# A change to a kernel

A Trainium2 kernel in raw Bass. Each change is traced through the code before it is run; then its result is given, and at the end why.

## The inputs

From the reference program:

~~~python
D_MODEL = 1024
BATCH = 1
SEQ = 256
DEPTH = 2
D_MIX = D_MODEL
POOL_WIDTH = D_MIX // 4
POOL_WINDOWS = (2, 4, 8, 16)
POOL_GROUP = POOL_WIDTH // len(POOL_WINDOWS)
QK_NOPE = 128
QK_ROPE = 64
V_HEAD = 128
ATTN_WIDTH = D_MIX - POOL_WIDTH
N_HEADS = ATTN_WIDTH // V_HEAD
Q_LORA = 384
KV_LORA = 256
IN_WIDTH = POOL_WIDTH + Q_LORA + KV_LORA + QK_ROPE
ROPE_THETA = 10000.0
Q_BLOCK = 128
N_EXPERTS = 64
TOP_K = 8
N_GROUPS = 8
TOPK_GROUPS = 4
D_EXPERT = D_MODEL // 4
ROUTED_SCALE = 2.5
DISPATCH_BLOCK = 256
DEEPNORM_ALPHA = (2.0 * DEPTH) ** 0.25
DEEPNORM_BETA = (8.0 * DEPTH) ** -0.25
LN_EPS = 1e-5
RMS_EPS = 1e-6
kernel_name = "hybrid_pool_mla_moe_deepnorm_adaln"
_drawn_inputs = setup_inputs
def setup_inputs(seed: int = 0) -> dict:
    key = jax.random.key(seed)
    ks = jax.random.split(key, 26)
    L, D, E, F = DEPTH, D_MODEL, N_EXPERTS, D_EXPERT
    def nrm(k, shape, scale):
        return jax.random.normal(k, shape, jnp.float32) * scale
    return {
        "x": nrm(ks[0], (BATCH, SEQ, D), 1.0),
        "c": nrm(ks[1], (BATCH, D), 1.0),
        "positions": (jnp.arange(SEQ, dtype=jnp.int32)[None, :]
                      + jax.random.randint(ks[2], (BATCH, 1), 0, 4096, dtype=jnp.int32)),
        "w_ada": nrm(ks[3], (L, D, 6 * D), D ** -0.5),
        "b_ada": nrm(ks[4], (L, 6 * D), 0.01),
        "w_in": nrm(ks[5], (L, D, IN_WIDTH), D ** -0.5),
        "q_norm_g": 1.0 + nrm(ks[6], (L, Q_LORA), 0.01),
        "kv_norm_g": 1.0 + nrm(ks[7], (L, KV_LORA), 0.01),
        "w_uq": nrm(ks[8], (L, Q_LORA, N_HEADS * (QK_NOPE + QK_ROPE)), Q_LORA ** -0.5),
        "w_ukv": nrm(ks[9], (L, KV_LORA, N_HEADS * (QK_NOPE + V_HEAD)), KV_LORA ** -0.5),
        "w_pool": nrm(ks[10], (L, len(POOL_WINDOWS), POOL_GROUP, POOL_GROUP), POOL_GROUP ** -0.5),
        "pool_scale": 1.0 + nrm(ks[11], (L, POOL_WIDTH), 0.1),
        "w_out": nrm(ks[12], (L, D_MIX, D), DEEPNORM_BETA * D_MIX ** -0.5),
        "ln1_g": 1.0 + nrm(ks[13], (L, D), 0.01),
        "ln1_b": nrm(ks[14], (L, D), 0.01),
        "w_router": nrm(ks[15], (L, D, E), D ** -0.5),
        "router_bias": nrm(ks[16], (L, E), 0.01),
        "w_exp_gate": nrm(ks[17], (L, E, D, F), D ** -0.5),
        "w_exp_up": nrm(ks[18], (L, E, D, F), D ** -0.5),
        "w_exp_down": nrm(ks[19], (L, E, F, D), DEEPNORM_BETA * F ** -0.5),
        "w_sh_gate": nrm(ks[20], (L, D, F), D ** -0.5),
        "w_sh_up": nrm(ks[21], (L, D, F), D ** -0.5),
        "w_sh_down": nrm(ks[22], (L, F, D), DEEPNORM_BETA * F ** -0.5),
        "ln2_g": 1.0 + nrm(ks[23], (L, D), 0.01),
        "ln2_b": nrm(ks[24], (L, D), 0.01),
    }
def setup_inputs(seed=0):
    import zlib
    import numpy as np
    out = dict(_drawn_inputs(seed))
    spreads = {}
    factors = {'q_norm_g': 7.072, 'kv_norm_g': 4.11}
    for name, (base, spread) in spreads.items():
        noise = np.random.default_rng([zlib.crc32(name.encode()), seed]).standard_normal(out[name].shape)
        drawn = base * np.exp(spread * noise) if base else spread * noise
        out[name] = __import__('jax').numpy.asarray(drawn.astype(out[name].dtype))
    for name, factor in factors.items():
        out[name] = (out[name] * factor).astype(out[name].dtype)
    return out
~~~

## The kernel

This version passes the check below. Parts that the changes do not touch are left out, as marked.

~~~python
from contextlib import ExitStack
import numpy as np
import concourse.bass as bass
from concourse import mybir
P = 128
F32 = mybir.dt.float32
F32R = mybir.dt.float32r
I32 = mybir.dt.int32
ALU = mybir.AluOpType
ACT = mybir.ActivationFunctionType
AX_X = mybir.AxisListType.X
NT = 2
T = NT * P
D = 1024
KT = D // P
# ... lines 16 to 19 left out
QL, KVL, ROPE, NOPE, VH = 384, 256, 64, 128, 128
# ... lines 21 to 26 left out
F = 256
FT = F // P
# ... lines 29 to 39 left out
ALPHA = (2.0 * L) ** 0.25
LN_EPS, RMS_EPS = 1e-5, 1e-6
ROUTED = 2.5
SCALE = float(QW) ** -0.5
NEG = -1e30
ADA_W = 2048
ADA_BUFS = 4
ADA_JOBS = ((None, 0, 8), (None, 16, 24))
CHUNKS = 4
CHUNK_W = 2 * D // CHUNKS
# ... lines 50 to 60 left out
C_ONE = C_UP + P
# ... lines 62 to 70 left out
C_SEL = C_STEP + T // QUAD_UNIT
C_SEL4 = C_SEL + 1
C_N = C_SEL4 + 4
def shape_constants():
# ... lines 75 to 109 left out
    first = band[:, :P, :].transpose(1, 0, 2).reshape(P, -1)
    second = band[:, P:, P:].transpose(1, 0, 2).reshape(P, -1)
    return c, np.ascontiguousarray(np.concatenate([first, second], axis=1).astype(np.float32))
def decoder_trunk(nc, x, c, positions, w_ada, b_ada, w_in, q_norm_g, kv_norm_g, w_uq, w_ukv, w_pool,
                  pool_scale, w_out, ln1_g, ln1_b, w_router, router_bias, w_exp_gate, w_exp_up,
                  w_exp_down, w_sh_gate, w_sh_up, w_sh_down, ln2_g, ln2_b, consts_dram, band_dram, out):
    mod_dram = nc.dram_tensor("mod_rows", (L, 6 * D), F32, kind="Internal").ap()
    ds = bass.ds
    with ExitStack() as ctx:
# ... lines 119 to 128 left out
        w2 = sb("w2", W2_W)
# ... lines 130 to 142 left out
        acc0 = sb("acc0", ADA_W)
# ... lines 144 to 152 left out
        wout3 = w1[:, 0:KT * D].rearrange("p (k n) -> p k n", k=KT)
        uq3 = w2[:, 0:3 * H * QW].rearrange("p (k n) -> p k n", k=3)
        ukv3 = ring[:, ADA_BUFS * ADA_W:ADA_BUFS * ADA_W + 2 * H * 256].rearrange("p (k n) -> p k n", k=2)
# ... lines 156 to 160 left out
        ones = const[:, C_ONE:C_ONE + P]
        freq = const[:, C_FREQ:C_FREQ + HALF]
        one_of_32 = const[:, C_SEL:C_SEL + 1]
        one_of_4 = const[:, C_SEL4:C_SEL4 + 4]
        g2_col, b2_col = colk[:, 0:KT], colk[:, KT:2 * KT]
        slot_at = [(ring, k * SLOT_W) for k in range(RING)] + [(flex, 0), (w1, 2 * NT * D)]
        def part_w(s, first, n):
            tensor, base = slot_at[s]
            return tensor[:, base + first:base + first + n]
# ... lines 170 to 173 left out
        def down_w(s):
            return part_w(s, 2 * KT * F, KT * F).rearrange("p (k d) -> p k d", k=FT)
        c32v = c32[:, :].rearrange("p (k n) -> p k n", k=KT)
        ada_at = [ring[:, i * ADA_W:(i + 1) * ADA_W] for i in range(3)] + [w1[:, 4 * ADA_W:5 * ADA_W]]
        ada = [a.rearrange("p (g n) -> p g n", g=4) for a in ada_at]
        next_at = [ring[:, i * ADA_W:(i + 1) * ADA_W] for i in range(6)] + [w1[:, 4 * ADA_W:5 * ADA_W], flex[:, 0:ADA_W]]
        next_p0 = [a.rearrange("p (g n) -> p g n", g=4) for a in next_at]
        def p0_chunk(c):
            base = c * P0_W if c < 3 else 2 * SLOT_W + NT * INW
            return ring[:, base:base + P0_W].rearrange("p (k h n) -> p k h n", k=KT, h=2)
# ... lines 184 to 214 left out
        hTb = moe(KT * P).rearrange("p (k n) -> p k n", k=KT)
        ST = scat[:, 0:T]
        y_hi, y_lo = scat[:, T:T + D], scat[:, T + D:T + 2 * D]
        S = scat[:, T + 2 * D:].rearrange("p (j n) -> p j n", j=NT)
# ... lines 219 to 222 left out
        midT = moe(FT * P).rearrange("p (k n) -> p k n", k=FT)
# ... lines 224 to 226 left out
        G2 = nc.alloc_sbuf_tensor_at("G2", [P, 2 * NT * E], F32R, offset=ghl_at)[:, :].rearrange("p (s j e) -> p s j e", s=2, j=NT)
        TW = 8 + P
        turn_by = (idg[:, 8:8 + TW], idg[:, 0:TW])
        slot_gates = [idg[:, a:a + 8].rearrange("p (s g) -> p s g", s=2) for a in (8 + P, 0)]
        Rc = moe(NT * 4).rearrange("p (j g) -> p j g", j=NT)
        gslot = moe(1)
        shmid = hTb[:, 0:4, :].rearrange("p k n -> p (k n)").rearrange("p (k t) -> p k t", k=FT)
        rbias = moe(E)
        assert mt[0] <= W2_W, mt
        shsil = temp[:, 1536:2048]
        def rt(i, n=NT * E):
            return temp[:, i:i + n]
        score = rt(0).rearrange("p (j e) -> p j e", j=NT)
# ... lines 240 to 245 left out
        G = rt(256).rearrange("p (j e) -> p j e", j=NT)
# ... lines 247 to 285 left out
        ps = ctx.enter_context(nc.psum_tensor("ps", [P, 8, 512], F32))
        acc3 = ps[:, 0:4, :].rearrange("p (j h) n -> p j h n", j=NT)
        MOD_BANK = (None, 6, 7)
# ... lines 289 to 292 left out
        names = """consts_in x_in c_in pos_in eps_set cT_done c32_ready bias1_in bias2_in mod_val_ready acc0_zeroed acc0_bias_in
        mod1_summed p0_done p0_evicted p0_columns cols2_in modl_ready mod_written n2_ready rope_ready layer_ready
# ... lines 295 to 297 left out
        pv_done pv_ready wout_in mix_done rows1_in rows2_in ln_stats ln_std cols_in t_ready h2A_ready h2D_ready
# ... lines 299 to 302 left out
        out_done ang_ready hi_ready place_ready order_done rc_ready ident_ready gates_split hi_copied hx_ready G_ready
        gT_done dve_link waits_passed dist_ready""".split()
        s = {n: sem(n) for n in names}
        ada_landed = [sem(f"ada_landed{i}") for i in range(ADA_BUFS)]
        ada_used = [sem(f"ada_used{i}") for i in range(ADA_BUFS)]
        p0_landed = [sem(f"p0_landed{i}") for i in range(CHUNKS * 2)]
        win_landed = [sem(f"win_landed{i}") for i in range(CHUNKS)]
        gu_landed = [[sem(f"gu_landed{half}_{i}") for i in range(SLOTS // 2)] for half in range(2)]
        down_landed = [sem(f"down_landed{i}") for i in range(SLOTS // 2)]
        def passed(eng):
            eng.sem_inc(s["waits_passed"], 1)
# ... lines 314 to 321 left out
        def start_counts(eng, counts="", twice="", ones=()):
# ... lines 323 to 326 left out
            for one in ones:
                eng.sem_inc(one, 1)
        @block.sync
        def _(sp):
# ... lines 331 to 334 left out
            def ada_tiles(l, part, kts):
                for kt in kts:
                    n = ADA_JOBS[l][part] + kt
                    sp.wait_ge(ada_used[n % ADA_BUFS], n // ADA_BUFS + 1)
                    src = w_ada[ds(l, 1), kt * P:(kt + 1) * P, part * ADA_W:(part + 1) * ADA_W]
                    sp.dma_start(ada[n % ADA_BUFS], src.rearrange("a p (g n) -> p (a g) n", g=4)).then_inc(ada_landed[n % ADA_BUFS], 16)
            def ada_bias(l, part):
                src = b_ada[ds(l, 1), part * ADA_W:(part + 1) * ADA_W]
                for g in range(4):
                    sp.dma_start(mod_bias[part][32 * g:32 * g + 32, :],
                                 src[:, g * 512:(g + 1) * 512].to_broadcast([32, 512])).then_inc(s[f"bias{part}_in"], 16)
            def store_mod(l, part):
                sp.wait_ge(s["mod_val_ready"], l * 2 + part)
                dst = mod_dram[ds(l, 1), part * ADA_W:(part + 1) * ADA_W].rearrange("a (g n) -> (a g) n", g=4)
                sp.dma_start(dst, mod_val[part][0:P:32, :]).then_inc(s["mod_written"], 16)
                sp.wait_ge(s["mod_written"], (l * 2 + part) * 16)
            def lay(w, l):
                return w[ds(l, 1)]
            def load_gate_up(l, half, slots, experts):
                dst, w = ((gate_w, w_exp_gate), (up_w, w_exp_up))[half]
                for slot, e in zip(slots, experts):
                    src = w[ds(l, 1), ds(e, 1)].rearrange("a b (p k) f -> p (a b k) f", k=KT)
                    sp.dma_start(dst(slot), src).then_inc(gu_landed[half][slot // 2], 16)
            def load_down(l, slots, experts):
                for slot, e in zip(slots, experts):
                    sp.dma_start(down_w(slot), w_exp_down[ds(l, 1), ds(e, 1)].rearrange("a b (p k) d -> p (a b k) d", k=FT)).then_inc(down_landed[slot // 2], 16)
            def row(dst, src, sm_):
                sp.dma_start(dst, src.to_broadcast([P, D])).then_inc(sm_, 16)
            def load_w_in(l, first, end, piece):
                src = lay(w_in, l).rearrange("a (k p) n -> p (a k) n", p=P)
                sp.dma_start(win3[:, first:end, :], src[:, first:end, :]).then_inc(win_landed[piece], 16)
            def vectors(l):
                sp.dma_start(colv[:, 0:3], lay(q_norm_g, l).rearrange("a (k p) -> p (a k)", p=P)).then_inc(s["vec_in"], 16)
                sp.dma_start(colv[:, 3:5], lay(kv_norm_g, l).rearrange("a (k p) -> p (a k)", p=P)).then_inc(s["vec_in"], 16)
                sp.dma_start(colv[:, 5:7], lay(pool_scale, l).rearrange("a (k p) -> p (a k)", p=P)).then_inc(s["vec_in"], 16)
# ... lines 370 to 372 left out
            def load_uq(l):
                sp.dma_start(uq3, lay(w_uq, l).rearrange("a (k p) n -> p (a k) n", p=P)).then_inc(s["uq_in"], 16)
            def load_ukv(l):
                sp.dma_start(ukv3, lay(w_ukv, l).rearrange("a (k p) n -> p (a k) n", p=P)).then_inc(s["ukv_in"], 16)
            sp.wait_ge(s["acc0_zeroed"], 1)
            for h in range(2):
                sp.dma_start(acc0[0:1, :].rearrange("a (c h n) -> a c h n", c=CHUNKS, h=2)[:, :, h, :],
                             b_ada[0:1, h * D:(h + 1) * D].rearrange("a (c n) -> a c n", c=CHUNKS)).then_inc(s["acc0_bias_in"], 16)
            sp.wait_ge(s["table_ready"], 1)
            for l in range(L):
                def mod_row(dst, m, sm_):
                    row(dst, mod_dram[ds(l, 1), m * D:(m + 1) * D], sm_)
                if l == 0:
                    for ck in range(CHUNKS):
                        if ck == CHUNKS - 1:
                            load_w_in(0, 2 * ck, 2 * ck + 2, ck)
                        for half in range(2):
                            kts = slice(half * KT // 2, (half + 1) * KT // 2)
                            for h in range(2):
                                first = h * D + ck * CHUNK_W // 2
                                src = w_ada[0:1, :, first:first + CHUNK_W // 2].rearrange("a (k p) n -> p (a k) n", p=P)
                                sp.dma_start(p0_chunk(ck)[:, kts, h, :], src[:, kts, :]).then_inc(p0_landed[2 * ck + half], 16)
                        if ck < CHUNKS - 1:
# ... lines 396 to 400 left out
                    sp.wait_ge(s["p0_done"], 3)
                    load_ukv(0)
# ... lines 403 to 410 stand in the diff
                    passed(sp)
                    def next_tiles(kts):
                        for kt in kts:
# ... lines 414 to 421 stand in the diff
                    passed(sp)
                    next_tiles((2, 4, 5, 6))
                    load_w_in(1, 5, 8, 3)
                    sp.wait_ge(s["gath_done"], (used + 1) * 2)
                    passed(sp)
# ... lines 427 to 432 stand in the diff
                    load_pool(1)
                    sp.wait_ge(s["p0_done"], CHUNKS + 1)
                    load_ukv(1)
                    ada_tiles(1, 1, (0, 1, 2, 3))
# ... lines 437 to 447 stand in the diff
                for half in range(2):
                    load_gate_up(l, half, (1,), (1,))
                load_down(l, (1,), (1,))
                ada_tiles(l, 2, (6, 7))
# ... lines 452 to 457 left out
                mod_row(g_row, 2, s["rows1_in"])
                for dst, src in ((g1_col, lay(ln1_g, l)), (b1_col, lay(ln1_b, l)),
# ... lines 460 to 465 stand in the diff
                sp.dma_start(down_w(3), lay(w_sh_down, l).rearrange("a (k p) d -> p (a k) d", p=P)).then_inc(s["sh_landed"], 16)
                for half in range(2):
# ... lines 468 to 471 left out
                row(lng_row, lay(ln2_g, l), s["rows2_in"])
                row(lnb_row, lay(ln2_b, l), s["rows2_in"])
# ... lines 474 to 512 left out
        def _(pe):
            mm = nc.tensor.matmul
            tr = nc.tensor.transpose
            start_counts(pe, "gate_done gu_done midT_done ST_done scat_done", "gath_done gT_done down_done",
                         [s["sh_free"], *ada_used])
# ... lines 518 to 520 left out
            pe.wait_ge(s["c32_ready"], 1)
            def keep_busy(bank, n, width=512):
                for _ in range(n):
                    mm(ps[:, bank, 0:width], ident, steady[:, 0:width], start=True, stop=True)
            def modulation(l, part, kts):
                for kt in kts:
                    n = ADA_JOBS[l][part] + kt
                    pe.wait_ge(ada_landed[n % ADA_BUFS], (n // ADA_BUFS + 1) * 16)
                    passed(pe)
                    for g in range(4):
                        last = mm(ps[32 * g:32 * g + 32, MOD_BANK[part], :], c32v[:, kt, :], ada[n % ADA_BUFS][:, g, :],
                                  start=kt == 0, stop=kt == KT - 1)
                    last.then_inc(ada_used[n % ADA_BUFS], 1)
            def project_in(kt, j, first, end):
                for half in range(2):
                    last = mm(ps[:, 2 * j + half, 0:HW], xT3[:, kt, j * P:(j + 1) * P],
                              win3[:, kt, half * HW:(half + 1) * HW], start=first, stop=end)
                if end:
                    last.then_inc(s["proj_done"], 1)
            loads = [0] * (SLOTS // 2)
            for l in range(L):
                if l == 0:
# ... lines 543 to 548 left out
                                          x3[:, j, kt * P:(kt + 1) * P], ident)
                        last.then_inc(s["xT_done"], 1)
                    keep_busy(7, 4)
# ... lines 552 to 575 stand in the diff
                        for i in range(2):
                            kt = 2 * c + i
                            pe.wait_ge(s["xT_ready"], kt + 1)
                            project_in(kt, 0, kt == 0, kt == KT - 1)
# ... lines 580 to 587 stand in the diff
                    def turn_x2(j):
                        pe.wait_ge(s["n2_ready"], j + 1)
                        if j:
# ... lines 591 to 596 left out
                    for kt in range(KT):
                        pe.wait_ge(p0_landed[kt], 48)
                        for g in range(4):
                            last = mm(ps[32 * g:32 * g + 32, 6, :], c32v[:, kt, :], next_p0[kt][:, g, :],
# ... lines 601 to 607 stand in the diff
                    for j in range(NT):
                        for i, kt in enumerate(WIN_ORDER):
                            if j == 0 and i in (0, 3, 6):
# ... lines 611 to 618 left out
                for g in range(2):
                    for i in range(2):
                        o = ps[i * 64:(i + 1) * 64, 1, :]
                        u = 2 * g + i
                        mm(o[:, g * T:(g + 1) * T], proj3[:, 0, u * 64:(u + 1) * 64], band0[:, u, :], start=True, stop=False)
                        last = mm(o[:, g * T + P:(g + 1) * T], proj3[:, 1, u * 64:(u + 1) * 64], band1[:, u, :], start=False, stop=True)
# ... lines 625 to 640 left out
                for g in range(2):
                    for i in range(2):
                        q = slice(i * 64, (i + 1) * 64)
                        last = mm(ps[q, 1, g * T:(g + 1) * T], wpool3[q, g, :], tmT3[q, g, :], start=True, stop=True)
# ... lines 645 to 653 left out
                for j in range(NT):
                    o = job_bank(j)[:, 0:H * ROPE].rearrange("p (h r) -> p h r", h=H)
                    for kt in range(3):
                        w = uq3[:, kt, :].rearrange("p (h n) -> p h n", h=H)[:, :, NOPE:QW]
                        last = mm(o, latT3[:, kt, j * P:(j + 1) * P], w, start=kt == 0, stop=kt == 2)
# ... lines 659 to 661 left out
                for hp in range(H // 2):
                    o = job_bank(n)
                    for i in range(2):
                        h = 2 * hp + i
                        for kt in range(3):
                            last = mm(o[:, i * T:(i + 1) * T], uq3[:, kt, h * QW:h * QW + NOPE], latT3[:, kt, :],
# ... lines 668 to 671 left out
                for hp in range(H // 2):
                    o = job_bank(n)
                    for i in range(2):
                        h = 2 * hp + i
                        for kt in range(2):
                            last = mm(o[:, i * T:(i + 1) * T], ukv3[:, kt, h * 256:h * 256 + NOPE], latT3[:, 3 + kt, :],
# ... lines 678 to 680 left out
                for j in range(NT):
                    for hh in range(2):
                        o = job_bank(n)[:, 0:3 * VH].rearrange("p (h n) -> p h n", h=3)
                        for kt in range(2):
                            w = ukv3[:, kt, :].rearrange("p (h n) -> p h n", h=H)[:, 3 * hh:3 * hh + 3, NOPE:256]
                            last = mm(o, latT3[:, 3 + kt, j * P:(j + 1) * P], w, start=kt == 0, stop=kt == 1)
# ... lines 687 to 691 left out
                for i in range(3):
                    for j in range(NT):
                        last = tr(ps[:, i // 2, (i % 2) * T + j * P:(i % 2) * T + (j + 1) * P],
# ... lines 695 to 701 stand in the diff
                        o = ps[:, h, j * P:j * P + (j + 1) * P]
# ... lines 703 to 708 stand in the diff
                        last = tr(ps[:, h, i * P:(i + 1) * P], sP[:, h % 2, i * P:(i + 1) * P], ident)
                    last.then_inc(s["pT_done"], 1)
                n = ADA_JOBS[l][1] + KT - 1
                pe.wait_ge(ada_used[n % ADA_BUFS], n // ADA_BUFS + 2)
                for g in range(4):
                    last = mm(ps[32 * g:32 * g + 32, MOD_BANK[1], :], ones[:, 0:32], acc0[:, g * 512:(g + 1) * 512],
                              start=True, stop=True)
# ... lines 716 to 733 stand in the diff
                        last = mm(acc3[:, j, half, :], xT3[:, kt, j * P:(j + 1) * P],
                                  wout3[:, kt, half * 512:(half + 1) * 512], start=kt == 0, stop=kt == KT - 1)
                    last.then_inc(s["mix_done"], 1)
# ... lines 737 to 748 left out
                keep_busy(0, 4)
                turn_normed(1)
                def shared(w, bank, f, kts=range(KT)):
                    for kt in kts:
                        last = mm(ps[:, bank, f * T:(f + 1) * T], w[:, kt, f * P:(f + 1) * P], xT3[:, kt, :],
# ... lines 754 to 758 left out
                for kt in range(KT):
                    pe.wait_ge(s["h2D_ready"], l * KT + kt + 1)
                    for j in range(NT):
                        last = mm(ps[:, j, 0:E], xT3[:, kt, j * P:(j + 1) * P], router3[:, kt, :],
# ... lines 763 to 775 left out
                mm(ps[:, 0, 0:E], upper, sel[:, 0, :], start=True, stop=True)
                mm(ps[:, 0, E:2 * E], ones, sel[:, 0, :], start=True, stop=False)
                mm(ps[:, 0, E:2 * E], upper, sel[:, 1, :], start=False, stop=True)
                for j in range(NT):
                    mm(ps[0:E, 0, 2 * E:3 * E], ones[:, 0:E], sel[:, j, :], start=j == 0, stop=j == 1)
                for j in range(NT):
                    last = mm(ps[0:E, 0, 3 * E:3 * E + 1], sel[:, j, :], ones[:, 0:1], start=j == 0, stop=j == 1)
# ... lines 783 to 786 left out
                mm(ps[0:1, 0, 4 * E:5 * E], ecol[0:E, 2:3], place[0:E, :], start=True, stop=True)
                mm(ps[0:1, 0, 5 * E:6 * E], const[0:E, C_NUM:C_NUM + 1], place[0:E, :], start=True, stop=True).then_inc(s["order_done"], 1)
                def gather(half):
                    q = slice(half * 512, (half + 1) * 512)
                    for j in range(NT):
                        for part in (hx_hi, hx_lo):
                            last = mm(ps[:, B_0 + half, :], S[:, j, :], part[:, j, q],
                                      start=j == 0 and part is hx_hi, stop=j == NT - 1 and part is hx_lo)
                    last.then_inc(s["gath_done"], 1)
                def turn_gathered(b, half):
                    pe.wait_ge(s["G_ready"], (b + l) * 2 + half + 1)
                    passed(pe)
                    for k in range(4):
                        c = 4 * half + k
                        last = tr(ps[:, B_1 - half, k * P:(k + 1) * P], G_sb[:, c * P:(c + 1) * P], ident)
                    last.then_inc(s["gT_done"], 1)
                def turned(b):
                    for j in range(NT):
                        last = mm(ps[:, B_T, j * TW:(j + 1) * TW], S[:, j, :], turn_by[j], start=True, stop=True)
                    last.then_inc(s["ST_done"], 1)
                b0 = B0 if l == 0 else total
                pe.wait_ge(s["S_ready"], b0 + 2 * l + 1)
# ... lines 809 to 813 left out
                passed(pe)
                turned(b0)
                pe.wait_ge(s["shmid_ready"], l + 1)
# ... lines 817 to 822 stand in the diff
                        for half in range(2):
# ... lines 824 to 833 stand in the diff
                for rd in range(NROUNDS):
                    if rd < HEAD:
                        pairs = (rd,)
# ... lines 837 to 841 left out
                    begin, end = end, btab_value(pe, rd + 1)
# ... lines 843 to 846 left out
                    with pe.Fori(begin, end) as b:
# ... lines 848 to 850 left out
                        def project(weights, bank):
                            for kt in range(KT):
                                for g, k in enumerate(slots):
                                    last = mm(ps[unit * g:unit * g + unit, bank, 0:F], hTb[:, kt, unit * g:unit * g + unit],
# ... lines 855 to 866 left out
                        for f in range(FT):
                            last = tr(ps[:, B_T, f * P:(f + 1) * P], mid.rearrange("p (q k) -> p k q", k=FT)[:, f, :], ident)
                        last.then_inc(s["midT_done"], 1)
                        gather(1)
                        def down(half, bank):
                            for f in range(FT):
                                for g, k in enumerate(slots):
                                    last = mm(ps[unit * g:unit * g + unit, bank, :], midT[:, f, unit * g:unit * g + unit],
                                              down_w(k)[:, f, half * 512:(half + 1) * 512], start=f == 0, stop=f == FT - 1)
# ... lines 876 to 880 left out
                        pe.wait_ge(s["G_ready"], (b + l) * 2 + 3)
# ... lines 882 to 884 left out
                        pe.wait_ge(s["G_ready"], (b + l) * 2 + 4)
                        turn_gathered(b + 1, 0)
                        pe.wait_ge(s["y0_ready"], b + 1)
                        turn_gathered(b + 1, 1)
                        for half in range(2):
                            if half == 1:
                                pe.wait_ge(s["y1_ready"], b + 1)
                            for j in range(NT):
                                for part in (y_hi, y_lo):
                                    last = mm(acc3[:, j, half, :], ST[:, j * P:(j + 1) * P],
                                              part[:, half * 512:(half + 1) * 512], start=False, stop=True,
# ... lines 896 to 901 left out
        def _(act):
# ... lines 903 to 908 left out
            start_counts(act, "sil_ready", "hT_ready G_ready")
            act.wait_ge(s["eps_set"], 1)
            act.wait_ge(s["cT_done"], 1)
            fn(c32v, ps[:, 4, 0:KT].unsqueeze(2).to_broadcast([P, KT, 32]), ACT.Silu).then_inc(s["c32_ready"], 1)
# ... lines 913 to 915 left out
            for l in range(L):
# ... lines 917 to 923 left out
                else:
                    table_for(ACT.Sqrt)
                    for j in range(NT):
                        act.wait_ge(s["ln_stats"], NT + j + 1)
                        fn(std[:, j:j + 1], mv[:, j, 1:2], ACT.Sqrt, bias=eps_ln).then_inc(s["ln_std"], 1)
                        act.wait_ge(s["modl_ready"], CHUNKS + 1)
                        for i, kt in enumerate(WIN_ORDER):
                            if i in (0, 3):
                                act.wait_ge(s["xT_done"], CHUNKS + 2 * j + (1 if i == 0 else 2))
# ... lines 933 to 956 left out
                for n in range(2, 12):
                    act.wait_ge(s["jobs_done"], l * 12 + n + 1)
                    b = ps[:, JOB_BANK[n % 5], :]
                    if n < 5:
                        dst, src = qT3[:, 2 * (n - 2):2 * (n - 2) + 2, :], b.rearrange("p (h t) -> p h t", h=2)
                    elif n < 8:
                        dst, src = kT3[:, 2 * (n - 5):2 * (n - 5) + 2, :], b.rearrange("p (h t) -> p h t", h=2)
                    else:
                        j, hh = divmod(n - 8, 2)
                        dst, src = v3[:, j, hh * 3 * VH:(hh + 1) * 3 * VH], b[:, 0:3 * VH]
                    fn(dst, src, ACT.Copy).then_inc(s["jobsA_ready"], 1)
# ... lines 968 to 1010 left out
                def gathered(b, half):
                    act.wait_ge(s["gath_done"], (b + l) * 2 + half + 1)
                    passed(act)
                    fn(G_sb[:, half * 512:(half + 1) * 512], ps[:, B_0 + half, :], ACT.Copy).then_inc(s["G_ready"], 1)
                def gathered_T(b, half):
                    act.wait_ge(s["gT_done"], (b + l) * 2 + half + 1)
                    passed(act)
                    fn(hTb[:, 4 * half:4 * half + 4, :], ps[:, B_1 - half, :].rearrange("p (k n) -> p k n", k=4), ACT.Copy).then_inc(s["hT_ready"], 1)
                b0 = B0 if l == 0 else total
                for half in range(2):
                    gathered(b0, half)
                for half in range(2):
                    gathered_T(b0, half)
                act.wait_ge(s["table_ready"], l + 2)
                passed(act)
                with act.Fori(0, NROUNDS) as r:
                    begin, end = blocks(act, r)
                    with act.Fori(begin, end) as b:
# ... lines 1029 to 1049 left out
        def _(pool):
            eng = nc.gpsimd
            start_counts(pool, "S_ready rc_ready dist_ready")
            eng.memset(acc0[:, :], 0.0).then_inc(s["acc0_zeroed"], 1)
# ... lines 1054 to 1057 left out
            for l in range(L):
# ... lines 1059 to 1066 left out
                if l == 0:
                    pool.wait_ge(s["mod1_summed"], 1)
                    eng.memset(acc0[:, 0:512], 0.0).then_inc(s["acc0_zeroed"], 1)
                first = B0 if l == 0 else last
# ... lines 1071 to 1075 left out
                one_hot(first + 2 * l + 1, 2).then_inc(s["S_ready"], 1)
# ... lines 1077 to 1082 left out
                pool.wait_ge(s["ST_done"], first + l + 1)
# ... lines 1084 to 1086 left out
                def one_round(rd, place, n):
                    begin, end = blocks(pool, rd)
# ... lines 1089 to 1100 left out
                    with pool.Fori(begin, end) as b:
# ... lines 1102 to 1115 left out
        def _(dve):
# ... lines 1117 to 1119 left out
            def plink(ins):
                links[1] += 1
                ins.then_inc(s["dve_link"], 1)
# ... lines 1123 to 1128 left out
            for j in range(NT):
                ins = v.tensor_scalar(ang[:, j, :], freq, posf[:, j:j + 1], None, ALU.mult)
            plink(ins)
            def reduce_angle(dst, quarter):
# ... lines 1133 to 1135 left out
                src = ang
                for part in TWO_PI_PARTS:
                    plink(v.scalar_tensor_tensor(dst, turns, -part, src, ALU.mult, ALU.add))
                    src = dst
                if quarter:
                    plink(v.tensor_scalar(dst, dst, 1.5707963267948966, None, ALU.add))
                return v.tensor_scalar(dst, dst, 3.1415925, -3.1415925, ALU.min, ALU.max)
            plink(reduce_angle(red, 1))
            reduce_angle(ang, 0).then_inc(s["ang_ready"], 1)
            for l in range(L):
                def link(ins, own=False):
                    links[1] += 1
                    ins.then_inc(s["dve_link"], 1)
                    dve.wait_ge(s["dve_link"], links[1])
                    if own:
                        passed(dve)
                def mod_value(part, plus_one):
                    n = ADA_JOBS[l][part] + KT - 1
                    if part == 1:
                        dve.wait_ge(s["mod1_summed"], l + 1)
                    else:
                        dve.wait_ge(ada_used[n % ADA_BUFS], n // ADA_BUFS + 2)
                    dve.wait_ge(s[f"bias{part}_in"], (l + 1) * 64)
                    first = v.tensor_tensor(mod_val[part], ps[:, MOD_BANK[part], :], mod_bias[part], ALU.add)
                    if plus_one is None:
# ... lines 1161 to 1166 stand in the diff
                def latents(j):
                    dve.wait_ge(s["std_ready"], l * NT + j + 1)
                    link(v.reciprocal(ssq[:, j, :], rms[:, j, :]))
                    for a, n, k in ((POOL, QL, 0), (POOL + QL, KVL, 1)):
# ... lines 1171 to 1181 stand in the diff
                                        ALU.add).then_inc(s["modl_ready"], 1)
                    dve.wait_ge(s["rope_ready"], 1)
                    project_out()
# ... lines 1185 to 1197 left out
                link(v.tensor_tensor(o1, o1, ktmp, ALU.subtract))
                link(v.tensor_tensor(ktmp, k1, sinv, ALU.mult))
                link(v.tensor_tensor(o2, o2, ktmp, ALU.add))
# ... lines 1201 to 1206 stand in the diff
                    ins = v.tensor_scalar(xT3[:, g, :], ps[:, 1, g * T:(g + 1) * T], colv[:, 5 + g:6 + g], None, ALU.mult)
                ins.then_inc(s["pool_ready"], 1)
                for j in range(NT):
# ... lines 1210 to 1216 left out
                    v.tensor_tensor(o2, q2, co, ALU.mult)
                    link(v.tensor_tensor(rtmp[:, j], q2, si, ALU.mult))
                    link(v.tensor_tensor(o1, o1, rtmp[:, j], ALU.subtract))
# ... lines 1220 to 1236 stand in the diff
                    if h >= 2:
                        dve.wait_ge(s["pT_done"], l * H + h - 1)
                    link(v.tensor_tensor(sP[:, h % 2, :], ps[:, h, 0:3 * P], mask, ALU.add))
# ... lines 1240 to 1250 left out
                def norm_stats(j, done, between=None):
                    for half in range(2):
# ... lines 1253 to 1259 left out
                        ins = v.bn_stats(bn[:, j, 6 * half:6 * half + 6], t3[:, j, q])
                    link(ins, own=True)
# ... lines 1262 to 1295 left out
                for k in range(NT * NG):
                    ins = v.max(t2[:, k, :], ch[:, k, :])
                link(ins)
# ... lines 1299 to 1304 left out
                for j in range(NT):
                    ins = v.tensor_tensor(cmp2[:, j], cmp2[:, j], lower, ALU.mult)
                link(ins)
# ... lines 1308 to 1316 left out
                for j in range(NT):
                    ins = v.max(top8[:, j, :], masked[:, j, :])
                link(ins, own=True)
                for j in range(NT):
                    ins = v.match_replace(sel[:, j, :], top8[:, j, :], masked[:, j, :], -3e38)
                link(ins)
# ... lines 1323 to 1342 left out
                for j in range(NT):
                    ins = v.tensor_scalar(G[:, j, :], G[:, j, :], grec[:, j:j + 1], ROUTED, ALU.mult, ALU.mult)
                link(ins)
# ... lines 1346 to 1350 left out
                v.tensor_tensor(shmid.rearrange("p k t -> p (k t)"), shsil, ps[:, 3, :], ALU.mult).then_inc(s["shmid_ready"], 1)
# ... lines 1352 to 1363 left out
                for rd, (a, b) in enumerate(((0, 4), (4, 6))):
                    ins = v.tensor_reduce(km[:, :, rd:rd + 1], kc[:, :, a:b].unsqueeze(2), AX_X, ALU.max)
                link(ins)
                link(v.tensor_tensor_scan(kcum, ones[0:1, 0:NROUNDS], kmax, ubase, ALU.mult, ALU.add))
# ... lines 1368 to 1387 left out
                with dve.Fori(0, NROUNDS) as r:
                    begin, end = blocks(dve, r)
                    with dve.Fori(begin, end) as b:
# ... lines 1391 to 1400 left out
                        v.tensor_copy(midT.rearrange("p k n -> p (k n)"), ps[:, B_T, 0:FT * P]).then_inc(s["midT_ready"], 1)
# ... lines 1402 to 1407 left out
                if l + 1 < L:
                    dve.sem_inc(s["layer_ready"], 1)
                    def fold():
                        dve.wait_ge(s["p0_done"], CHUNKS + 1)
                        dve.wait_ge(s["acc0_bias_in"], 48)
                        v.tensor_tensor(acc0[:, 0:512], ps[:, 6, :], acc0[:, 0:512], ALU.add).then_inc(s["p0_evicted"], 1)
                        dve.wait_ge(s["p0_columns"], CHUNKS + 1)
                        dve.wait_ge(s["cols2_in"], 32)
                        shift, scale = ps[:, 7, 0:KT], ps[:, 7, KT:2 * KT]
                        v.scalar_tensor_tensor(modl[:, KT:2 * KT], scale, 1.0, g2_col, ALU.add, ALU.mult)
                        link(v.scalar_tensor_tensor(b2_col, scale, 1.0, b2_col, ALU.add, ALU.mult))
                        v.tensor_tensor(modl[:, 0:KT], shift, b2_col, ALU.add).then_inc(s["modl_ready"], 1)
# ... lines 1420 to 1427 left out
                for j in range(NT):
                    for half in range(2):
                        q = slice(half * 512, (half + 1) * 512)
                        link(v.tensor_tensor(t3[:, j, q], acc3[:, j, half, :], g_row[:, q], ALU.mult))
                        ins = v.scalar_tensor_tensor(t3[:, j, q], x3[:, j, q], ALPHA, t3[:, j, q], ALU.mult, ALU.add)
                    ins.then_inc(s["sum2_ready"], 1)
# ... lines 1434 to 1442 left out
_INS = ["x", "c", "positions", "w_ada", "b_ada", "w_in", "q_norm_g", "kv_norm_g", "w_uq", "w_ukv", "w_pool",
        "pool_scale", "w_out", "ln1_g", "ln1_b", "w_router", "router_bias", "w_exp_gate", "w_exp_up",
# ... lines 1445 to 1459 left out
~~~

## The check

Each version is built for the chip and then run in the instruction-level simulator with its race detector on. The run must end, and the outputs must be finite and agree with the reference within bounds. A version can fail by a data race, a semaphore race, a deadlock, NaN or inf, wrong values, a read of memory that it has not written, or a refusal by the build. The simulator fills memory that was never written with NaN and refuses most reads of bytes that still belong to an earlier tile.

## Change 1, to the kernel above

~~~diff
--- before.py
+++ after.py
@@ -403,8 +403,6 @@
                     ada_tiles(0, 1, (0, 1, 2, 3))
                     ada_bias(0, 1)
                     ada_bias(0, 2)
-                    for dst, src in ((g2_col, lay(ln2_g, 0)), (b2_col, lay(ln2_b, 0))):
-                        sp.dma_start(dst, src.rearrange("a (k p) -> p (a k)", p=P)).then_inc(s["cols2_in"], 16)
                 else:
                     quads, used = btab_value(sp, NROUNDS - 1), btab_value(sp, NROUNDS)
                     sp.wait_ge(s["gu_done"], quads)
@@ -414,8 +412,6 @@
                             src = w_ada[1:2, kt * P:(kt + 1) * P, 0:ADA_W]
                             sp.dma_start(next_p0[kt], src.rearrange("a p (g n) -> p (a g) n", g=4)).then_inc(p0_landed[kt], 16)
                     next_tiles((0, 1, 3, 7))
-                    ada_bias(1, 1)
-                    ada_bias(1, 2)
                     sp.wait_ge(s["acc0_zeroed"], 2)
                     sp.dma_start(acc0[0:P:32, 0:512], b_ada[1:2, 0:ADA_W].rearrange("a (g n) -> (a g) n", g=4)).then_inc(s["acc0_bias_in"], 16)
                     sp.wait_ge(s["down_done"], quads * 2)
@@ -427,6 +423,8 @@
                     load_w_in(1, 0, 3, 0)
                     load_w_in(1, 3, 5, 1)
                     sp.wait_ge(s["layer_ready"], 1)
+                    ada_bias(1, 1)
+                    ada_bias(1, 2)
                     vectors(1)
                     sp.dma_start(band_sb, band_dram).then_inc(s["band_in"], 16)
                     load_uq(1)
@@ -437,11 +435,16 @@
                 sp.wait_ge(s["proj_done"], (l + 1) * NT)
                 if l:
                     sp.wait_ge(s["x2_ready"], NT)
-                sp.dma_start(wout3, lay(w_out, l).rearrange("a (k p) n -> p (a k) n", p=P)).then_inc(s["wout_in"], 16)
+                def load_w_out(first, end):
+                    src = lay(w_out, l).rearrange("a (k p) n -> p (a k) n", p=P)
+                    sp.dma_start(wout3[:, first:end, :], src[:, first:end, :]).then_inc(s["wout_in"], 16)
                 sp.dma_start(router3, lay(w_router, l).rearrange("a (p k) e -> p (a k) e", k=KT)).then_inc(s["router_in"], 16)
                 row(lng_row, lay(ln1_g, l), s["rows1_in"])
                 row(lnb_row, lay(ln1_b, l), s["rows1_in"])
-                ada_tiles(l, 1, (4, 5, 6, 7))
+                ada_tiles(l, 1, (4, 5))
+                load_w_out(0, 4)
+                ada_tiles(l, 1, (6, 7))
+                load_w_out(4, 8)
                 ada_tiles(l, 2, (0, 1, 2, 3))
                 sp.wait_ge(s["jobs_done"], (l + 1) * 12)
                 ada_tiles(l, 2, (4, 5))
@@ -460,6 +463,9 @@
                                  (sc2_col, mod_dram[ds(l, 1), 4 * D:5 * D]), (sh2_col, mod_dram[ds(l, 1), 3 * D:4 * D])):
                     sp.dma_start(dst, src.rearrange("a (p k) -> p (a k)", k=KT)).then_inc(s["cols_in"], 16)
                 sp.dma_start(rbias, lay(router_bias, l).to_broadcast([P, E])).then_inc(s["rbias_in"], 16)
+                if l == 0:
+                    for dst, src in ((g2_col, lay(ln2_g, 0)), (b2_col, lay(ln2_b, 0))):
+                        sp.dma_start(dst, src.rearrange("a (k p) -> p (a k)", p=P)).then_inc(s["cols2_in"], 16)
                 sp.wait_ge(s["pv_ready"], (l + 1) * H)
                 sp.dma_start(gate_w(3), lay(w_sh_gate, l).rearrange("a (p k) f -> p (a k) f", k=KT)).then_inc(s["sh_landed"], 16)
                 sp.dma_start(up_w(3), lay(w_sh_up, l).rearrange("a (p k) f -> p (a k) f", k=KT)).then_inc(s["sh_landed"], 16)
@@ -552,24 +558,15 @@
                     pe.wait_ge(s["x_in"], 16)
                     turn_x(0)
                     turn_x(1)
-                    def sum_chunk(c):
-                        for kt in range(KT):
-                            if kt % 4 == 0:
-                                pe.wait_ge(p0_landed[2 * c + kt // 4], 32)
-                            g = kt % 4
-                            last = mm(ps[32 * g:32 * g + 32, 6, :], c32v[:, kt, :],
-                                      p0_chunk(c)[:, kt].rearrange("p h n -> p (h n)"), start=kt < 4, stop=kt >= 4)
-                        last.then_inc(s["p0_done"], 1)
                     def turn_chunk(c):
-                        pe.wait_ge(s["p0_evicted"], c + 1)
+                        pe.wait_ge(s["p0_done"], c + 1)
                         for i in range(2):
                             for h in range(2):
                                 at_col = c * CHUNK_W + h * CHUNK_W // 2 + i * P
                                 last = mm(ps[:, 7, h * KT + 2 * c + i:h * KT + 2 * c + i + 1], acc0[:, at_col:at_col + P],
-                                          one_of_32, start=True, stop=True)
+                                          ones[:, 0:1], start=True, stop=True)
                         last.then_inc(s["p0_columns"], 1)
-                    sum_chunk(0)
-                    keep_busy(7, 1)
+                    keep_busy(6, 4)
                     turn_chunk(0)
                     for c in range(CHUNKS):
                         pe.wait_ge(win_landed[c], 16)
@@ -580,8 +577,6 @@
                             if i and c + 1 < CHUNKS:
                                 turn_chunk(c + 1)
                             project_in(kt, 1, kt == 0, kt == KT - 1)
-                            if i == 0 and c + 1 < CHUNKS:
-                                sum_chunk(c + 1)
                         if c < 2:
                             turn_x(c + 2)
                 else:
@@ -601,7 +596,7 @@
                                       start=kt == 0, stop=kt == KT - 1)
                     last.then_inc(s["p0_done"], 1)
                     turn_x2(0)
-                    pe.wait_ge(s["p0_evicted"], CHUNKS + 1)
+                    pe.wait_ge(s["p0_evicted"], 1)
                     for i in range(4):
                         last = mm(ps[:, 7, i:2 * KT:4], acc0[:, i * P:(i + 1) * P], one_of_4, start=True, stop=True)
                     last.then_inc(s["p0_columns"], 1)
@@ -695,7 +690,7 @@
                                   qr3[:, j, i * P:(i + 1) * P], ident)
                 last.then_inc(s["qrT_done"], 1)
                 pe.wait_ge(s["jobsA_ready"], (l + 1) * 10)
-                modulation(l, 2, (0, 1))
+                keep_busy(6, 1)
                 pe.wait_ge(s["qrT_ready"], l + 1)
                 for h in range(H):
                     for j in range(NT):
@@ -703,6 +698,8 @@
                         mm(o, qT3[:, h, j * P:(j + 1) * P], kT3[:, h, 0:(j + 1) * P], start=True, stop=False)
                         last = mm(o, qrT3[:, h // 2, j * P:(j + 1) * P], krT3[:, h % 2, 0:(j + 1) * P], start=False, stop=True)
                     last.then_inc(s["scores_done"], 1)
+                    if h in (1, 3):
+                        modulation(l, 2, (h // 2,))
                 def turn_probs(h):
                     pe.wait_ge(s["probs_ready"], l * H + h + 1)
                     for i in range(3):
@@ -716,18 +713,17 @@
                 last.then_inc(s["mod1_summed"], 1)
                 turn_probs(0)
                 modulation(l, 2, (2,))
-                modulation(l, 2, (3,))
                 for h in range(H):
                     if h + 1 < H:
                         turn_probs(h + 1)
-                    if h < 4:
-                        modulation(l, 2, (4 + h,))
+                    if h < 5:
+                        modulation(l, 2, (3 + h,))
                     pe.wait_ge(s["PT_ready"], l * H + h + 1)
                     v = [v3[:, j, h * VH:(h + 1) * VH] for j in range(NT)]
                     mm(ps[:, h, 0:P], v[0], PT[:, h % 2, 0:P], start=True, stop=True)
                     mm(ps[:, h, P:2 * P], v[0], PT[:, h % 2, P:2 * P], start=True, stop=False)
                     mm(ps[:, h, P:2 * P], v[1], PT[:, h % 2, 2 * P:3 * P], start=False, stop=True).then_inc(s["pv_done"], 1)
-                pe.wait_ge(s["wout_in"], (l + 1) * 16)
+                pe.wait_ge(s["wout_in"], (l + 1) * 32)
                 pe.wait_ge(s["pv_ready"], (l + 1) * H)
                 def mix(j, half):
                     for kt in range(KT):
@@ -817,6 +813,10 @@
                 passed(pe)
                 for j in reversed(range(NT)):
                     if j == 0:
+                        pe.wait_ge(s["G_ready"], (b0 + l + 1) * 2)
+                        passed(pe)
+                        turn_gathered(b0, 0)
+                        turn_gathered(b0, 1)
                         pe.wait_ge(s["order_read"], l + 1)
                         passed(pe)
                     for f in range(FT):
@@ -824,10 +824,6 @@
                             last = mm(acc3[:, j, half, :], shmid[:, f, j * P:(j + 1) * P],
                                       down_w(3)[:, f, half * 512:(half + 1) * 512], start=f == 0, stop=f == FT - 1)
                 last.then_inc(s["sh_free"], 1)
-                pe.wait_ge(s["G_ready"], (b0 + l + 1) * 2)
-                passed(pe)
-                turn_gathered(b0, 0)
-                turn_gathered(b0, 1)
                 pe.wait_ge(s["table_ready"], l + 2)
                 passed(pe)
                 end = btab_value(pe, 0)
@@ -1161,6 +1157,18 @@
                         return first
                     link(first)
                     return v.tensor_scalar(mod_val[part][plus_one, :], mod_val[part][plus_one, :], 1.0, None, ALU.add)
+                def gate_part(kts):
+                    for kt in kts:
+                        n = ADA_JOBS[l][1] + kt
+                        buf, tile = n % ADA_BUFS, ada_at[n % ADA_BUFS]
+                        dve.wait_ge(ada_landed[buf], (n // ADA_BUFS + 1) * 16)
+                        passed(dve)
+                        if kt == 0:
+                            ins = v.tensor_scalar(acc0[:, :], tile, c32v[:, kt, 0:1], None, ALU.mult)
+                        else:
+                            ins = v.scalar_tensor_tensor(acc0[:, :], tile, c32v[:, kt, 0:1], acc0[:, :], ALU.mult, ALU.add)
+                        ins.then_inc(ada_used[buf], 1)
+                        dve.wait_ge(ada_used[buf], n // ADA_BUFS + 2)
                 def project_out():
                     dve.wait_ge(s["proj_done"], (l + 1) * NT)
                     v.tensor_copy(proj3[:, 1, :].rearrange("p (b n) -> p b n", b=2), ps[:, 2:4, 0:HW]).then_inc(s["projD_ready"], 1)
@@ -1171,11 +1179,18 @@
                         ins = v.tensor_scalar(proj3[:, j, a:a + n], proj3[:, j, a:a + n], ssq[:, j, k:k + 1], None, ALU.mult)
                     ins.then_inc(s["lat_ready"], 1)
                 if l == 0:
+                    dve.wait_ge(s["c32_ready"], 1)
                     dve.wait_ge(s["acc0_bias_in"], 32)
                     for c in range(CHUNKS):
-                        dve.wait_ge(s["p0_done"], c + 1)
                         part = acc0[:, c * CHUNK_W:(c + 1) * CHUNK_W]
-                        v.tensor_tensor(part, ps[:, 6, :], part, ALU.add).then_inc(s["p0_evicted"], 1)
+                        for kt in range(KT):
+                            if kt % 4 == 0:
+                                dve.wait_ge(p0_landed[2 * c + kt // 4], 32)
+                            ins = v.scalar_tensor_tensor(part, p0_chunk(c)[:, kt].rearrange("p h n -> p (h n)"), c32v[:, kt, 0:1], part,
+                                                         ALU.mult, ALU.add)
+                            if kt < KT - 1:
+                                link(ins)
+                        ins.then_inc(s["p0_done"], 1)
                         dve.wait_ge(s["p0_columns"], c + 1)
                         v.tensor_copy(modl[:, 2 * c:2 * c + 2], ps[:, 7, 2 * c:2 * c + 2])
                         v.tensor_scalar(modl[:, KT + 2 * c:KT + 2 * c + 2], ps[:, 7, KT + 2 * c:KT + 2 * c + 2], 1.0, None,
@@ -1201,6 +1216,7 @@
                 v.tensor_copy(krp[:, :, 1, ROPE:P], krp[:, :, 0, 0:ROPE]).then_inc(s["krp_ready"], 1)
                 dve.wait_ge(s["tm_done"], l + 1)
                 v.tensor_copy(tmT3, ps[:, 1, :].rearrange("p (g t) -> p g t", g=2)).then_inc(s["tm_ready"], 1)
+                gate_part((0, 1))
                 dve.wait_ge(s["pool_done"], l + 1)
                 dve.wait_ge(s["vec_in"], (l + 1) * 48)
                 for g in range(2):
@@ -1220,17 +1236,7 @@
                     v.tensor_tensor(rtmp[:, j], q1, si, ALU.mult).then_inc(s["jobsD_ready"], 1)
                     dve.wait_ge(s["jobsD_ready"], l * NT + j + 1)
                     v.tensor_tensor(o2, o2, rtmp[:, j], ALU.add).then_inc(s["qr_ready"], 1)
-                for kt in range(KT):
-                    n = ADA_JOBS[l][1] + kt
-                    buf, tile = n % ADA_BUFS, ada_at[n % ADA_BUFS]
-                    dve.wait_ge(ada_landed[buf], (n // ADA_BUFS + 1) * 16)
-                    passed(dve)
-                    if kt == 0:
-                        ins = v.tensor_scalar(acc0[:, :], tile, c32v[:, kt, 0:1], None, ALU.mult)
-                    else:
-                        ins = v.scalar_tensor_tensor(acc0[:, :], tile, c32v[:, kt, 0:1], acc0[:, :], ALU.mult, ALU.add)
-                    ins.then_inc(ada_used[buf], 1)
-                    dve.wait_ge(ada_used[buf], n // ADA_BUFS + 2)
+                gate_part(range(2, KT))
                 dve.wait_ge(s["qrT_done"], l + 1)
                 def scores(h):
                     dve.wait_ge(s["scores_done"], l * H + h + 1)
~~~

### Trace

1. Hunks in order.
 - SP: the layer-0 `cols2_in` loads (`g2_col`, `b2_col`) leave the early block and reappear after `rbias`.
 - SP: `ada_bias(1, 1)` and `ada_bias(1, 2)` move behind the wait on `layer_ready`.
 - SP: the `wout3` load splits into two DMAs (`wout_in` 32 per layer), interleaved with ada tiles 4 to 7.
 - PE: `sum_chunk` is removed; `turn_chunk` waits `p0_done` and multiplies by `ones[:, 0:1]`; `keep_busy(6, 4)` is new.
 - PE: the `p0_evicted` target becomes 1.
 - PE: modulation part 2 is spread over scores and PV; `keep_busy(6, 1)` is new.
 - PE: the first `turn_gathered` pair moves between the j=1 and j=0 shared-expert matmuls.
 - DVE: new `gate_part`; chunk sums are done in place in `acc0`; the gate loop is split (0,1) and 2 to 7.

2. Chunk sums: is the arithmetic the same? Each trip does `part = chunk[:, kt] * c32v[:, kt, 0:1] + part`, so partition p of `acc0` holds its share over eight kt. The bias sits in row 0 only, over zeros. `ones[:, 0:1]` then sums all 128 partitions, so the bias counts once. This replaces the sum over four 32-row groups of replicated rows with `one_of_32`. The values agree.

3. Order of those sums on DVE. The Trainium skill's Vector engine page says that the pipeline drain does not make a same-engine read-after-write safe. For kt 0 to 6 `link(ins)` waits on `dve_link`. For kt=7 the result increments `p0_done`, PE waits for c+1, and DVE then waits `p0_columns` c+1. The next chunk is another 512 columns. The inputs are guarded by `p0_landed[2 * c + kt // 4]` at 32, with both h DMAs counted (16 each), and by `c32_ready` and `acc0_bias_in` 32. This closes.

4. Can SP overwrite a chunk that DVE still reads? `sp.wait_ge(s["p0_done"], 3)` precedes `load_ukv(0)` (ring 8192 to 11264) and the printed early ada loads (ring 0 to 6144, and w1). Chunks 0 to 2 occupy 0 to 12288, at 4096 each. The third `p0_done` follows linked reads of all three. Layer 1's fifth increment comes from PE, after DVE's four; `fold` waits 5. `p0_evicted` now has one printed increment, in `fold`, matching the target 1. Nothing is wrong here.

5. `gate_part((0, 1))` earlier: is `acc0` free? In layer 0 its last PE reader is `turn_chunk(3)`, awaited through `p0_columns` 4. In layer 1 `fold` waits `p0_columns` 5. Tiles n=0 and 1 are issued before SP waits `proj_done`. Each step waits its own `ada_used[buf]` before the next, so the accumulation is ordered.

6. Does the SP interleave hang? Tiles 4 and 5 need `ada_used[0]` and `[1]` at 2, given by gate trips 0 and 1 after `tm_ready`. `load_w_out(0, 4)` adds no wait. Tiles 6 and 7 need trips 2 and 3, the start of the second gate call, whose tiles were issued earlier. Trips 4 to 7 release part 2's n=8 to 11. No circle appears. `wout_in` reaches 32 then 64, and PE waits `(l + 1) * 32`, the full counts. The `wout3` range, w1 0 to 8192, misses ada buffer 3 at w1 8192 to 10240.

7. Part 2 modulation: scores h=1 and h=3 give kt 0 and 1; kt 2 follows `turn_probs(0)`; PV h=0 to 4 gives kt 3 to 7. Every kt is covered once, in order, with `start` at kt 0. SP's n=12 and 13 need kt 0 and 1; n=14 and 15 need kt 2 and 3. All are reached before the kt that needs them. Where DVE calls `mod_value(2, ...)` is left out, so its place against `turn_probs(5)` cannot be checked.

8. `keep_busy` in bank 6: the first writes before any printed layer-0 use of that bank. The second follows `jobsA_ready` 10, and part 1's result enters bank 6 later, with start set. Bank 6 has no printed reader in that window.

9. `cols2_in` and `ada_bias`: `fold` still waits `cols2_in` 32, and `mod_value` still waits `(l + 1) * 64`. Which memory `mod_bias` occupies is left out.

10. `turn_gathered` between j=1 and j=0: which buffers are live then? The remaining matmuls read `shmid[:, f, j * P:(j + 1) * P]` with j=0, f=0 and 1. The definition is `shmid = hTb[:, 0:4, :]` reshaped, 4 × 128 = 512 columns, that is FT=2 times T=256. For j=0 the columns read are 0 to 127 and 256 to 383, inside hTb's first four kt blocks.

11. What does `turn_gathered(b0, 0)` release? It increments `gT_done` to `(b0 + l) * 2 + 1`. ACT's `gathered_T(b0, 0)` waits exactly `act.wait_ge(s["gT_done"], (b + l) * 2 + half + 1)`, then writes `hTb[:, 4 * half:4 * half + 4, :]`. With half=0 this is hTb blocks 0 to 3, the whole of `shmid`.

12. Does anything hold ACT until PE has read j=0? ACT's printed run is `gathered(b0, 0)`, `gathered(b0, 1)`, `gathered_T(b0, 0)`, `gathered_T(b0, 1)`, then `table_ready`. `gathered` waits `gath_done` only. No `sh_free` wait stands between, and `sh_free` is incremented by PE after the j=0 matmuls. Formerly the transposes came after those matmuls on PE, so `gT_done` itself covered the reads; that cover is lost.

13. Could timing save it? PE after the transposes still waits `order_read`, then runs four matmuls. The Trainium skill's overview says that the engines run in parallel and synchronise only through semaphores, so PE's later matmuls are not ordered with ACT's copy. The two accesses touch the same bytes, one a write. On a schedule where ACT is first, the shared expert for tokens 0 to 127 would also multiply gathered columns instead of `shmid`, but the missing order exists on any schedule.

14. Weighing: the other moves keep a closing wait where the lines are printed. The overlap of `shmid` with `hTb` is first met in layer 0, between ACT's `gathered_T(b0, 0)` write and PE's j=0 shared-expert reads. The race detector should report it before any output comparison. The forecast is a data race in SBUF.

Verdict before the run: it fails with a data race (chance of passing: 4 in 100).

### Result

The version failed with a data race.

~~~text
RaceCondition: Single-core race (core 0)
WRITE(w2) without proper synchronization with prior op READ(w2) which is PE instruction #395, but this WRITE is only synchronized with PE instructions through #389.
Prior Instruction I-1543 :  PE Matmult out=[dt.float32@ps_set+512:[[4096, 128], [1, 512]]] in=[dt.float32@ring_set+23040:[[24576, 128], [1, 512]], dt.float32@w2_set:[[3456, 128], [1, 128]]] start_tensor_calc=True stop_tensor_calc=False tile_size=(128, 128) tile_position=(0, 0) 
Current Instruction I-8547 : ACT Activation out=[dt.float32@w2_set:[[3456, 128], [1, 512]]] in=[dt.float32@ps_set+3584:[[4096, 128], [1, 512]], 0, 1, 0] func=ActivationFunctionType.Copy  update:S[hT_ready]++1
~~~

## Trying a fix

Steps 10 to 13 found this: the READ of `w2` by PE #395, writing PSUM at 512, is the j=0, half=1 shared matmul; the WRITE is `gathered_T(b0, 0)` from bank 7, ordered only through #389. ACT needs this layer's `sh_free`, which keeps the transposes early.

~~~diff
--- before.py
+++ after.py
@@ -1016,4 +1016,5 @@
                 for half in range(2):
                     gathered(b0, half)
+                act.wait_ge(s["sh_free"], l + 2)
                 for half in range(2):
                     gathered_T(b0, half)
~~~

`sh_free` starts at one and its last j=0 matmul adds one per layer, so l + 2 covers every `shmid` read before ACT overwrites `hTb`. ACT already waited for those matmuls indirectly before the change, so no circle appears. The next increment is PE's own, ordered after the counted one. The risk is a left-out increment of `sh_free`, or a later fault that this race hid, in layer 1 for instance; both look unlikely. Chance of passing: 86 in 100.

The patched version passed the check.

The run confirms that the `sh_free` wait closes the race and that no deadlock or later fault shows in the simulator; the patched version was not run on a chip. The patch cures the fault. It gives up the overlap of ACT's two copies with the j=0 matmuls; the half=1 copy writes blocks 4 to 7 and needs no such wait. Moving both `turn_gathered` calls back would also order the reads, but would take back that hunk.

## Why change 1 failed

The rule is in the code: `shmid = hTb[:, 0:4, :]` and the copy in `gathered_T` use the same bytes, so PE's reads of `shmid` must finish before that copy. Before the change both `turn_gathered` calls followed `last.then_inc(s["sh_free"], 1)`, so PE's own order put those reads ahead of `gT_done`.

A chip could be harmed too: engines synchronize only through semaphores, so j=0 could multiply gathered columns (not run).

The trace in hindsight. The forecast was right, and steps 10 to 12 decided it. Recounted: chunk width 8 × 2 × 256 = 4096, `ukv3` at 8192 to 11264, `wout3` 0 to 8192, part 2 tiles kt 3 to 7 over h=0 to 4, four j=0 matmuls.

The exact `gT_done` value in step 11 leans on the left-out body of `start_counts`. Steps 7 and 9 left the place of `mod_value(2, ...)` and the memory of `mod_bias` open. The patched version keeps those moves and passes, which settles these doubts for the simulator. No second fault showed.

To carry over. When a step that signals another engine is moved earlier, list what that engine then reads and writes, and in SBUF check every alias of those bytes for conflicting accesses, at least one of the two a write, that now come after the signal with no other wait to order them; in PSUM check every access by another engine to the same bank and quadrant, reads included. Here a view reused the storage of `hTb`, and only the old issue order kept it safe.
